# A change to a kernel

A Trainium2 kernel in raw Bass. Each change is traced through the code before it is run; then its result is given, and at the end why.

## The inputs

From the reference program:

~~~python
D_MODEL = 2048
BATCH = 1
SEQ = 256
DEPTH = 1
HEAD_DIM = 128
MIX_WIDTH = D_MODEL
ATTN_WIDTH = MIX_WIDTH // 2
GMLP_WIDTH = MIX_WIDTH - ATTN_WIDTH
ATTN_HEADS = ATTN_WIDTH // HEAD_DIM
KV_HEADS = max(1, ATTN_HEADS // 4)
Q_PER_KV = ATTN_HEADS // KV_HEADS
KV_WIDTH = KV_HEADS * HEAD_DIM
GMLP_HEAD_DIM = 128
GMLP_HEADS = GMLP_WIDTH // GMLP_HEAD_DIM
IN_WIDTH = ATTN_WIDTH + 2 * KV_WIDTH + 2 * GMLP_WIDTH
WINDOW = 128
BLOCK = 128
CHUNK = 128
ROPE_THETA = 500000.0
ROPE_DIM = HEAD_DIM // 4
N_GROUPS = 4
EXPERTS_PER_GROUP = 4
TOP_K = 2
D_EXPERT = D_MODEL // 2
N_MOD = 6
EPS = 1e-6
NEG_INF = -1e30
kernel_name = 'hybrid_swa_gmlp_hmoe_block'
_drawn_inputs = setup_inputs
def setup_inputs(seed: int = 0) -> dict:
    key = jax.random.key(seed)
    ks = jax.random.split(key, 24)
    f32 = jnp.float32
    def nrm(k, shape, scale):
        return jax.random.normal(k, shape, f32) * scale
    def gain(k, shape):
        return 1.0 + 0.02 * jax.random.normal(k, shape, f32)
    G, E, D, F = N_GROUPS, EXPERTS_PER_GROUP, D_MODEL, D_EXPERT
    x = nrm(ks[0], (BATCH, SEQ, D), 1.0)
    c = nrm(ks[1], (BATCH, D), 1.0)
    offset = jax.random.randint(ks[2], (BATCH, 1), 0, 4096, dtype=jnp.int32)
    positions = offset + jnp.arange(SEQ, dtype=jnp.int32)[None, :]
    return {
        'x': x,
        'c': c,
        'positions': positions,
        'w_ada': nrm(ks[3], (DEPTH, D, N_MOD * D), 0.5 * D ** -0.5),
        'b_ada': nrm(ks[4], (DEPTH, N_MOD * D), 0.02),
        'g_mix_pre': gain(ks[5], (DEPTH, D)),
        'g_mix_post': gain(ks[6], (DEPTH, D)),
        'w_in': nrm(ks[7], (DEPTH, D, IN_WIDTH), D ** -0.5),
        'sink_logits': nrm(ks[8], (DEPTH, ATTN_HEADS), 1.0),
        'gmlp_norm_g': gain(ks[9], (DEPTH, GMLP_HEADS, GMLP_HEAD_DIM)),
        'w_spatial': nrm(ks[10], (DEPTH, GMLP_HEADS, CHUNK, CHUNK), CHUNK ** -0.5),
        'b_spatial': gain(ks[11], (DEPTH, GMLP_HEADS, CHUNK)),
        'g_group_out': gain(ks[12], (DEPTH, MIX_WIDTH)),
        'w_out': nrm(ks[13], (DEPTH, MIX_WIDTH, D), MIX_WIDTH ** -0.5),
        'g_ffn_pre': gain(ks[14], (DEPTH, D)),
        'g_ffn_post': gain(ks[15], (DEPTH, D)),
        'w_router_group': nrm(ks[16], (DEPTH, D, G), D ** -0.5),
        'b_router_group': nrm(ks[17], (DEPTH, G), 0.01),
        'w_router_expert': nrm(ks[18], (DEPTH, D, G, E), D ** -0.5),
        'b_router_expert': nrm(ks[19], (DEPTH, G, E), 0.01),
        'w_gate': nrm(ks[20], (DEPTH, G, E, D, F), D ** -0.5),
        'w_up': nrm(ks[21], (DEPTH, G, E, D, F), D ** -0.5),
        'w_down': nrm(ks[22], (DEPTH, G, E, F, D), F ** -0.5),
    }
def setup_inputs(seed=0):
    import zlib
    import numpy as np
    out = dict(_drawn_inputs(seed))
    spreads = {}
    factors = {'g_mix_pre': 2.998,
     'g_mix_post': 3.081,
     'sink_logits': 64.0,
     'gmlp_norm_g': 8.0,
     'g_ffn_post': 25.512,
     'b_router_expert': 4.852,
     'b_spatial': 8.0,
     'b_router_group': 8.0}
    for name, (base, spread) in spreads.items():
        noise = np.random.default_rng([zlib.crc32(name.encode()), seed]).standard_normal(out[name].shape)
        drawn = base * np.exp(spread * noise) if base else spread * noise
        out[name] = jnp.asarray(drawn.astype(out[name].dtype))
    for name, factor in factors.items():
        out[name] = (out[name] * factor).astype(out[name].dtype)
    return out
~~~

## The kernel

This version passes the check below. Parts that the changes do not touch are left out, as marked.

~~~python
from contextlib import ExitStack
import numpy as np
import concourse.bass as bass
from concourse import mybir
F32 = mybir.dt.float32
I32 = mybir.dt.int32
ALU = mybir.AluOpType
ACT = mybir.ActivationFunctionType
AX = mybir.AxisListType
P = 128
SEQ, D = 256, 2048
TT = SEQ // P
KC = D // P
HEADS, KV, HD = 8, 2, 128
N_IN = 3584
O_K, O_V, O_U, O_G = 1024, 1280, 1536, 2560
GROUPS, EPG = 4, 4
E = GROUPS * EPG
FF = 1024
HALF = 1024
CH = 512
WIN = N_IN // CH
WOUT = D // CH
BLK = 64
BLOCKS = SEQ // BLK
CAP = BLK
MAX_EXTRA = (2 * SEQ - 1) // (CAP + 1)
SLOTS = 6
ROPE = HD // 4
HR = ROPE // 2
THETA = 500000.0
EPS = 1e-6
SCALE = HD ** -0.5
NEG = -1e30
FAR = 4096.0
MAGIC = 12582912.0
TWO_PI = (6.28125, 1.9340515136718750e-3, 1.2556659146735911e-6)
PI_SAFE = 3.1415925
SC1, SH1, GT1, GT2, SH2, SC2 = range(6)
MOD_COLUMN = {SH1: 0, SC1: 1, GT1: 2, SH2: 3, SC2: 4, GT2: 5}
HALVES = 12
PE_HALVES = (0, 1, 2, 3, 9)
T_GROUPS = ([("aT", n) for n in range(8)] + [("wsT", n) for n in range(2)]
# ... lines 44 to 47 left out
T_AT = {g: i for i, g in enumerate(T_GROUPS)}
class Steps:
    def __init__(self, engine, sem):
        self.engine, self.sem, self.n = engine, sem, 0
    def add(self, ins):
        ins.then_inc(self.sem, 1)
        self.n += 1
        return self.n
    def link(self, ins):
        self.engine.wait_ge(self.sem, self.add(ins))
def hybrid_block(nc, x, c, positions, w_ada, b_ada, g_mix_pre, g_mix_post, w_in, sink,
                 gmlp_g, w_spatial, b_spatial, g_group, w_out, g_ffn_pre, g_ffn_post,
                 w_rg, b_rg, w_re, b_re, w_gate, w_up, w_down, out):
    with ExitStack() as ctx:
        def sb(name, shape, dt=F32):
            return ctx.enter_context(nc.sbuf_tensor(name, shape, dt))
        def sem(name):
            return ctx.enter_context(nc.semaphore(name))
        ring = sb("ring", [P, SLOTS, 4096])
        X = sb("X", [P, 4096])
        Gt = sb("Gt", [P, 2, D])
        A = sb("A", [P, 4096])
        T = sb("T", [P, KC, SEQ])
        Z = sb("Z", [P, TT * N_IN])
        mod_rows = sb("mod_rows", [P, HALF])
        bias_rows = sb("bias_rows", [P, HALF])
        gain_rows = sb("gain_rows", [P, HALF])
        c_wide = sb("c_wide", [P, KC, 32])
        w_router = sb("w_router", [P, KC, GROUPS + E])
        ident = sb("ident", [P, P])
        rows4 = sb("rows4", [P, P])
        before = sb("before", [P, P])
# ... lines 80 to 83 left out
        av = A[:].rearrange("p (t d) -> p t d", t=TT)
        zv = Z[:].rearrange("p (t n) -> p t n", t=TT)
        hv = Z[:, 0:TT * D].rearrange("p (t d) -> p t d", t=TT)
# ... lines 87 to 90 left out
        G2, sh2 = X[:, 0:D], X[:, D:2 * D]
        kT = A[:, 0:512].rearrange("p (k s) -> p k s", k=KV)
        qT = A[:, 512:1536].rearrange("p (h s) -> p h s", h=HEADS)
        S = A[:, 1536:3584].rearrange("p (h s) -> p h s", h=HEADS)
        pT = [A[:, 3584:4096], A[:, 512:1024]]
        pT = [b.rearrange("p (h c s) -> p h c s", h=2, c=2) for b in pT]
        xT = X[:].rearrange("p (c s) -> p c s", c=KC)
# ... lines 98 to 102 left out
        y_gained = xv
        Y = T[:].rearrange("p c s -> p (c s)").rearrange("p (t d) -> p t d", t=TT)
        ZM = Z[:, 4096:7168]
        wpickT = ZM[:, 0:256]
        slot_id = ZM[:, 256:256 + BLOCKS * P].rearrange("p (b s) -> p b s", b=BLOCKS)
        route = ZM[:, 768:1536]
        items_f = ZM[0:1, 1536:1536 + 1024]
        mix_scratch = ZM[:, 2560:2560 + CH]
        ones = sb("ones", [P, P])
        inv_freq = sb("inv_freq", [P, HR])
        pos_i = sb("pos_i", [P, TT], I32)
        angle = sb("angle", [P, 2, TT, HR])
        turns = mod_rows[:, 0:2 * TT * HR].rearrange("p (a t n) -> p a t n", a=2, t=TT)
        sink_b = sb("sink_b", [P, HEADS])
        router_b = sb("router_b", [P, GROUPS + E])
        stats = sb("stats", [P, 96])
# ... lines 119 to 122 left out
        ps = ctx.enter_context(nc.psum_tensor("ps", [P, 8, CH], F32))
        flat = ps[:].rearrange("p b n -> p (b n)")
        ada_acc, ada_wide = flat[:, 0:1024], flat[:, 1024:2048]
        W0B, T0B = 4, 6
# ... lines 127 to 129 left out
        slot_free = [sem(f"slot_free{s}") for s in range(SLOTS)]
        chunk_in = [sem(f"chunk_in{s}") for s in range(2)]
        bias_in, gainrow_in = sem("bias_in"), sem("gainrow_in")
        constants = sem("constants")
        vec_chain, act_chain, pool_chain = sem("vec_chain"), sem("act_chain"), sem("pool_chain")
        c_silu, vec_ps, c_ready = sem("c_silu"), sem("vec_ps"), sem("c_ready")
        x_square = sem("x_square")
        rows_ready, wide_done, wide_out = sem("rows_ready"), sem("wide_done"), sem("wide_out")
        scaled, a_ready = sem("scaled"), sem("a_ready")
        fT_done, fT_out = sem("fT_done"), [sem("fT_out_vector"), sem("fT_out_scalar")]
        y_clear = sem("y_clear")
        t_done = sem("t_done")
        t_out = [sem("t_out_vector"), sem("t_out_scalar")]
        w_done, z_out = sem("w_done"), sem("z_out")
        trig_in, trig = sem("trig_in"), sem("trig")
        roped = sem("roped")
        bias_max, probs, pv_done, o_out = sem("bias_max"), sem("probs"), sem("pv_done"), sem("o_out")
        vn_ready, mixed_done, gated = sem("vn_ready"), sem("mixed_done"), sem("gated")
        y_square, y_ready = sem("y_square"), sem("y_ready")
        mix_square, h_ready, h_square, f_ready = (sem(n) for n in (
            "mix_square", "h_ready", "h_square", "f_ready"))
        logits_done, gap_ready, gap_exp = sem("logits_done"), sem("gap_ready"), sem("gap_exp")
        chosen, ranks_done, list_ready = sem("chosen"), sem("ranks_done"), sem("list_ready")
        pick_ready, gathered, xT_ready = sem("pick_ready"), sem("gathered"), sem("xT_ready")
        wpick_ready, wpickT_done, wpickT_ready = (sem(n) for n in (
            "wpick_ready", "wpickT_done", "wpickT_ready"))
        silu_ready, hid_ready = sem("silu_ready"), sem("hid_ready")
# ... lines 157 to 171 left out
        def ada_slot(s):
            return ring[:, s, :].rearrange("p (k n) -> p k n", k=4)
        def chunk_slot(s):
            return ring[:, s, :].rearrange("p (k n) -> p k n", k=8)
        def down_slot(s):
            return ring[:, s, :].rearrange("p (k n) -> p k n", k=2)
        USED = [HALVES] * 4 + [0, 0]
        FREED = [HALVES] * 4 + [WIN + WOUT, 1]
        def wait_products(eng, last, i):
            eng.wait_ge(slot_free[last % SLOTS], i * 2 + (FREED[last % SLOTS] + last // SLOTS + 1))
        GATHER_BANK = [0, 1, 2, 3, 4, 2, 3, 4]
        GATE_UP, DOWN = 7, 11
        block = ctx.enter_context(nc.Block())
        @block.sync
        def _(sp):
            for n in range(HALVES):
                col = D * MOD_COLUMN[n // 2] + HALF * (n % 2)
                for s in range(4):
                    if n:
                        sp.wait_ge(slot_free[s], n)
                    ahead = 4 * n + s - 4 * 5
                    if ahead >= 0:
# ... lines 194 to 201 left out
                if n // 2 in gain_of:
                    g = gain_of[n // 2][0:1, HALF * (n % 2):HALF * (n % 2 + 1)]
                    to = gain_rows[0:97:32, :] if n in PE_HALVES else gain_rows[:]
                    sp.dma_start(to, g.broadcast_to([to.shape[0], HALF])).then_inc(gainrow_in, 16)
            def load_expert(i, e):
                for q in range(12):
                    s = q % SLOTS
                    sp.wait_ge(slot_free[s], i * 2 + (FREED[s] + q // SLOTS))
                    if q == 5:
                        sp.wait_ge(w_done, TT * (WIN + WOUT))
                    if q < 8:
                        w = gate_d if q % 2 == 0 else up_d
                        src, dst = w[:, bass.ds(e, 1), 4 * (q // 2):4 * (q // 2) + 4, :], ada_slot(s)
                    else:
                        src, dst = down_d[:, bass.ds(e, 1), 2 * (q - 8):2 * (q - 8) + 2, :], down_slot(s)
                    sp.dma_start(dst.unsqueeze(1), src).then_inc(landed[s], 16)
            sp.wait_ge(chunk_in[1], 16 * (WIN + WOUT))
            with sp.Fori(0, E) as i:
# ... lines 220 to 256 left out
            def load_chunk(m, w_d, col):
                for half in range(2):
                    s = 4 + half
                    if m and half == 0:
                        pool.wait_ge(slot_free[4], m)
                    elif m:
                        pool.wait_ge(w_done, TT * m)
                    pool.dma_start(chunk_slot(s), w_d[:, 8 * half:8 * half + 8, col:col + CH]).then_inc(chunk_in[half], 16)
# ... lines 265 to 289 left out
        def _(act):
# ... lines 291 to 307 left out
            def wide(n):
                act.wait_ge(wide_done, n + 1)
                to = mod_to[n // 2][:, HALF * (n % 2):HALF * (n % 2 + 1)]
                nc.scalar.copy(to, ada_wide).then_inc(wide_out, 1)
            def t_group(name, n):
                g = T_AT[name, n]
                return g % 2 == 1, g
            def t_copy(name, n, to):
                odd, g = t_group(name, n)
                if odd:
                    act.wait_ge(t_done, g + 1)
                    src = ps[:, T0B + 1, :]
                    nc.scalar.copy(to, src).then_inc(t_out[1], 1)
            def z_chunk(m):
                for t in range(TT):
                    act.wait_ge(w_done, 2 * m + t + 1)
                    nc.scalar.activation(zv[:, t, CH * m:CH * m + CH], ps[:, W0B + t, :],
                                         ACT.Copy if m < 3 else ACT.Gelu).then_inc(z_out, 1)
# ... lines 326 to 335 left out
            act.wait_ge(scaled, 2)
            act.dma_start(gain_v, gmlp_g.rearrange("a h d -> a (h d)").broadcast_to([P, HEADS * HD])).then_inc(gain_in, 16)
            for n in range(2):
                t_copy("wsT", n, wsT[:, 4 * n:4 * n + 4, :])
# ... lines 340 to 349 left out
            def scores(t):
                for n in range(4):
                    t_copy(f"s{t}", n, S[:, 2 * n:2 * n + 2, :])
            def softmax(t):
                act.wait_ge(bias_max, t + 1)
                for h in range(HEADS):
                    ins = nc.scalar.activation(S[:, h, :], S[:, h, :], ACT.Exp, bias=stats[:, 16 + h:17 + h],
                                               scale=SCALE, accum_out=stats[:, 24 + h:25 + h])
                nc.scalar.activation(stats[:, 32:40], stats[:, 40:48], ACT.Exp).then_inc(probs, 1)
            def probs_out(t):
                for n in range(4):
                    odd, g = t_group(f"p{t}", n)
                    if odd and (n >= 2 or t):
                        act.wait_ge(pv_done, 4 * t + n - 1)
                    t_copy(f"p{t}", n, pT[n % 2])
# ... lines 365 to 377 left out
            for t in range(TT):
                nc.scalar.activation(A[:, 1536 + 1024 * t:2560 + 1024 * t], zv[:, t, 0:1024], ACT.Square,
                                     accum_out=stats[:, 48 + t:49 + t]).then_inc(y_square, 1)
            z_chunk(6)
            def yT_copy(n):
                odd, g = t_group("yT", n)
                if odd:
                    act.wait_ge(t_done, g + 1)
                    for k in range(2):
                        ins = nc.scalar.activation(T[:, 2 * n + k, :], ps[:, T0B + 1, SEQ * k:SEQ * k + SEQ], ACT.Copy,
                                                   scale=vec_cols[:, 16 + 2 * n + k:17 + 2 * n + k])
                    ins.then_inc(t_out[1], 1)
            for t in range(TT):
                act.wait_ge(gated, 3 + t)
                act.wait_ge(y_square, t + 1)
                nc.scalar.activation(A[:, 1536 + 1024 * t:2560 + 1024 * t], zv[:, t, O_U:O_U + 1024], ACT.Square,
                                     accum_out=stats[:, 50 + t:51 + t]).then_inc(y_square, 1)
                for n in (2 * t, 2 * t + 1):
                    yT_copy(n)
            for n in range(4, 8):
                yT_copy(n)
            for m in range(WOUT):
                if m != 2:
                    wide((9, 10, None, 11)[m])
                for t in range(TT):
                    act.wait_ge(w_done, 2 * (WIN + m) + t + 1)
                    if m or t:
                        act.wait_ge(mix_square, 2 * m + t)
                    nc.scalar.activation(mix_scratch, ps[:, W0B + t, :], ACT.Square,
                                         accum_out=stats[:, 56 + 4 * t + m:57 + 4 * t + m]).then_inc(mix_square, 1)
                    nc.scalar.copy(av[:, t, CH * m:CH * m + CH], ps[:, W0B + t, :]).then_inc(z_out, 1)
            def square_h(t):
                act.wait_ge(h_ready, t + 1)
                nc.scalar.activation(T[:, :, P * t:P * t + P], hv[:, t, :].rearrange("p (k s) -> p k s", k=KC), ACT.Square,
                                     accum_out=stats[:, 64 + t:65 + t]).then_inc(h_square, 1)
            def fT_copy(n):
                t = n // 4
                act.wait_ge(fT_done, n + 1)
                act.wait_ge(h_square, t + 1)
                nc.scalar.copy(T[:, 4 * (n % 4):4 * (n % 4) + 4, P * t:P * t + P],
                               ps[:, n % 4, :].rearrange("p (k s) -> p k s", k=4)).then_inc(fT_out[1], 1)
            square_h(0)
            fT_copy(0)
            fT_copy(1)
            square_h(1)
            fT_copy(2)
            fT_copy(3)
            fT_copy(5)
            fT_copy(7)
            act.wait_ge(gap_ready, 1)
            nc.scalar.activation(route[:, 200:210], route[:, 180:190], ACT.Exp).then_inc(gap_exp, 1)
            def gather_out(g, width):
                for u in range(8):
                    act.wait_ge(gathered, g * 8 + (u + 2))
                    nc.scalar.copy(xT[:, 2 * u:2 * u + 2, 0:width],
                                   ps[:, GATHER_BANK[u], 0:2 * width].rearrange("p (c s) -> p c s", c=2)).then_inc(xT_ready, 1)
            def expert(i):
                wait_products(act, GATE_UP, i)
                act.wait_ge(hid_ready, i + 1)
                nc.scalar.activation(silu_s, ps[:, 0, :], ACT.Silu).then_inc(silu_ready, 1)
                act.wait_ge(wpickT_done, i + 2)
                nc.scalar.copy(wpickT, ps[:, 7, 0:256]).then_inc(wpickT_ready, 1)
                wait_products(act, DOWN, i)
                nc.scalar.copy(down_s[:], flat[:, 2560:3584]).then_inc(down_ready, 1)
            for s in (wpickT_ready, down_ready):
                act.sem_inc(s, 1)
            with act.Fori(0, GROUPS) as g:
                gather_out(g, EPG * BLK)
                for m in range(EPG):
                    expert(g * EPG + m)
            act.wait_ge(list_ready, 1)
            n_extra = act.value_load(items[0:1, 0:1], min_val=0, max_val=MAX_EXTRA)
            with act.If(n_extra > 0):
# ... lines 451 to 453 left out
            for t in range(TT):
                act.wait_ge(summed, n_extra * 8 + (8 * E + 4 * t + 5))
                nc.scalar.activation(av[:, t, :], Y[:, t, :], ACT.Square,
                                     accum_out=stats[:, 68 + t:69 + t]).then_inc(out_square, 1)
        @block.vector
        def _(dve):
            ch = Steps(dve, vec_chain)
            V = nc.vector
            def rsqrt_mean(to, square_sum, n):
                w = to.shape[-1]
                v, y, t = (newton[:, 4 * k:4 * k + w] for k in range(3))
                ch.link(V.tensor_scalar(v, square_sum, 1.0 / n, EPS, ALU.mult, ALU.add))
                ch.link(V.tensor_scalar(y.bitcast(I32), v.bitcast(I32), 1, None, ALU.logical_shift_right))
                ch.link(V.tensor_scalar(y.bitcast(I32), y.bitcast(I32), -1.0, float(0x5f3759df), ALU.mult, ALU.add))
                for step in range(3):
                    ch.link(V.tensor_tensor(t, y, y, ALU.mult))
                    ch.link(V.scalar_tensor_tensor(t, t, -0.5, v, ALU.mult, ALU.mult))
                    last = V.scalar_tensor_tensor(y if step < 2 else to, t, 1.5, y, ALU.add, ALU.mult)
                    if step < 2:
                        ch.link(last)
                return last
            dve.wait_ge(vec_ps, 1)
            ch.link(V.tensor_copy(vec_cols[:], ps[:, 7, 0:40]))
            V.tensor_copy(c_wide[:], vec_cols[:, 0:16].unsqueeze(2).broadcast_to([P, KC, 32])).then_inc(c_ready, 1)
            dve.wait_ge(small_in, 7 * 16)
            dve.wait_ge(constants, 2)
# ... lines 480 to 495 left out
            def rows(n):
                kind = n // 2
                dve.wait_ge(slot_free[3], n + 1)
                dve.wait_ge(bias_in, 16 * (n + 1))
                if n:
# ... lines 501 to 511 left out
            def t_copy(name, n, to):
                g = T_AT[name, n]
                if g % 2 == 0:
                    dve.wait_ge(t_done, g + 1)
                    src = ps[:, T0B, :]
                    V.tensor_copy(to, src).then_inc(t_out[0], 1)
            def scale_half(h):
                dve.wait_ge(wide_out, h + 1)
                cols = slice(HALF * h, HALF * h + HALF)
                for t in range(TT):
                    ins = V.scalar_tensor_tensor(av[:, t, cols], xv[:, t, cols], stats[:, 2 + t:3 + t], G1[:, cols], ALU.mult, ALU.mult)
                ins.then_inc(scaled, 1)
            def shift_half(h):
                dve.wait_ge(wide_out, 3 + h)
                dve.wait_ge(scaled, h + 1)
                cols = slice(HALF * h, HALF * h + HALF)
                for t in range(TT):
                    ins = V.tensor_tensor(av[:, t, cols], av[:, t, cols], sh1[:, cols], ALU.add)
                ins.then_inc(a_ready, 1)
# ... lines 531 to 577 left out
            NQ = HEADS + KV
# ... lines 579 to 594 left out
            def scores(t):
                for n in range(4):
                    t_copy(f"s{t}", n, S[:, 2 * n:2 * n + 2, :])
                dve.wait_ge(t_out[0], (T_AT[f"s{t}", 3] + 2) // 2)
                dve.wait_ge(t_out[1], (T_AT[f"s{t}", 3] + 1) // 2)
                if t:
                    dve.wait_ge(probs, t)
                ch.link(V.tensor_reduce(stats[:, 8:16], S, AX.X, ALU.max))
                ch.link(V.scalar_tensor_tensor(stats[:, 8:16], stats[:, 8:16], SCALE, sink_b[:], ALU.mult, ALU.max))
                V.tensor_tensor(stats[:, 40:48], sink_b[:], stats[:, 8:16], ALU.subtract)
                V.tensor_scalar(stats[:, 16:24], stats[:, 8:16], -1.0, None, ALU.mult).then_inc(bias_max, 1)
            def probs_out(t):
                dve.wait_ge(probs, t + 1)
                ch.link(V.tensor_tensor(stats[:, 72:80], stats[:, 24:32], stats[:, 32:40], ALU.add))
                ch.link(V.reciprocal(stats[:, 80:88], stats[:, 72:80]))
                for n in range(4):
                    if T_AT[f"p{t}", n] % 2 == 0 and (n >= 2 or t):
                        dve.wait_ge(pv_done, 4 * t + n - 1)
                    t_copy(f"p{t}", n, pT[n % 2])
                dve.wait_ge(pv_done, 4 * t + 4)
                o = zv[:, t, 0:1024].rearrange("p (h d) -> p h d", d=HD)
                V.tensor_tensor(o, flat[:, CH * W0B:CH * W0B + 1024].rearrange("p (h d) -> p h d", d=HD),
                                stats[:, 80:88].unsqueeze(2).broadcast_to([P, HEADS, HD]), ALU.mult).then_inc(o_out, 1)
            scores(0)
            products(7, range(4))
# ... lines 620 to 658 left out
            def yT_copy(n):
                if T_AT["yT", n] % 2 == 0:
                    dve.wait_ge(t_done, T_AT["yT", n] + 1)
                    for k in range(2):
                        ins = V.tensor_scalar(T[:, 2 * n + k, :], ps[:, T0B, SEQ * k:SEQ * k + SEQ],
                                              vec_cols[:, 16 + 2 * n + k:17 + 2 * n + k], None, ALU.mult)
                    ins.then_inc(t_out[0], 1)
# ... lines 666 to 677 left out
            def mix_gain(m, t):
                dve.wait_ge(wide_out, 6)
                dve.wait_ge(z_out, 2 * (WIN + m) + t + 1)
                part = av[:, t, CH * m:CH * m + CH]
                ch.link(V.tensor_tensor(part, part, Gt[:, 0, CH * m:CH * m + CH], ALU.mult))
            for t in range(TT):
                mix_gain(0, t)
            products(11, range(4))
            for t in range(TT):
                mix_gain(1, t)
            for t in range(TT):
                mix_gain(2, t)
            dve.wait_ge(x2_in, 16)
            dve.wait_ge(wide_out, HALVES)
            for t in range(TT):
                mix_gain(3, t)
                dve.wait_ge(mix_square, 2 * WOUT - 1 + t)
                ch.link(V.tensor_reduce(stats[:, 4 + t:5 + t], stats[:, 56 + 4 * t:60 + 4 * t], AX.X, ALU.add))
                ch.link(rsqrt_mean(stats[:, 6 + t:7 + t], stats[:, 4 + t:5 + t], D))
                V.scalar_tensor_tensor(hv[:, t, :], av[:, t, :], stats[:, 6 + t:7 + t], hv[:, t, :], ALU.mult, ALU.add).then_inc(h_ready, 1)
                dve.wait_ge(h_ready, t + 1)
                ch.link(V.tensor_tensor(av[:, t, :], hv[:, t, :], G2, ALU.mult))
                dve.wait_ge(h_square, t + 1)
                ch.link(rsqrt_mean(stats[:, 66 + t:67 + t], stats[:, 64 + t:65 + t], D))
                V.scalar_tensor_tensor(av[:, t, :], av[:, t, :], stats[:, 66 + t:67 + t], sh2, ALU.mult, ALU.add).then_inc(f_ready, 1)
            for n in (4, 6):
                dve.wait_ge(fT_done, n + 1)
                V.tensor_copy(T[:, 4 * (n % 4):4 * (n % 4) + 4, P:2 * P],
                              ps[:, n % 4, :].rearrange("p (k s) -> p k s", k=4)).then_inc(fT_out[0], 1)
            def r3(at, n):
                return route[:, at:at + TT * n].rearrange("p (t n) -> p t n", t=TT)
            def r1(at):
                return route[:, at:at + TT]
            iota4 = route[:, 0:4].unsqueeze(1).broadcast_to([P, TT, 4])
            def over4(s):
                return s.unsqueeze(2).broadcast_to([P, TT, 4])
            def first_of(to, logits, top, work, at):
                ch.link(V.tensor_tensor(work, logits, over4(top), ALU.is_lt))
                ch.link(V.scalar_tensor_tensor(work, work, 100.0, iota4, ALU.mult, ALU.add))
                ch.link(V.tensor_reduce(at, work, AX.X, ALU.min))
                return V.tensor_tensor(to, iota4, over4(at), ALU.is_equal)
            L = r3(8, 20)
# ... lines 720 to 722 left out
            weighted = route[:, 96:128].rearrange("p (t g e) -> p t g e", t=TT, g=GROUPS)
            esel2 = r3(130, 4)
            gaps = r3(180, 5)
            gexp = r3(200, 5)
            dve.wait_ge(logits_done, 1)
            dve.wait_ge(constants, 3)
            bias = router_b[:].unsqueeze(1).broadcast_to([P, TT, 20])
            ch.link(V.tensor_tensor(L, ps[:, W0B, 0:40].rearrange("p (t n) -> p t n", t=TT), bias, ALU.add))
            ch.link(V.tensor_reduce(gmax, L[:, :, 0:4], AX.X, ALU.max))
            V.tensor_tensor(gaps[:, :, 0:4], L[:, :, 0:4], over4(gmax), ALU.subtract)
            ch.link(first_of(pick_g, L[:, :, 0:4], gmax, work, at))
            for t in range(TT):
                ins = V.tensor_tensor(weighted[:, t], L[:, t, 4:20].rearrange("p (g e) -> p g e", g=GROUPS),
                                      pick_g[:, t].unsqueeze(2).broadcast_to([P, GROUPS, EPG]), ALU.mult)
# ... lines 737 to 774 left out
                def over_j(s):
                    return s.unsqueeze(1).broadcast_to([1, 7, 48])
# ... lines 777 to 800 left out
                ch.link(ins)
            def picks(g, experts, ids):
                dve.wait_ge(gathered, g * 8 + 1)
                for m, e in enumerate(experts):
                    for t in range(TT):
                        ins = V.tensor_scalar(pick[:, t, BLK * m:BLK * m + BLK], ids[:, 0:BLK],
                                              rank[:, bass.ds(e + 16 * t, 1)], None, ALU.is_equal)
                ins.then_inc(pick_ready, 1)
            def add(i, n):
                t, col = n // 4, CH * (n % 4)
                dve.wait_ge(spread, i * 8 + (n + 1))
                V.tensor_tensor(Y[:, t, col:col + CH], Y[:, t, col:col + CH], ps[:, 2 + n % 2, :], ALU.add).then_inc(summed, 1)
            def expert(i, e, ids, then=None):
                dve.wait_ge(wpickT_done, i + 1)
                for t in range(TT):
                    ins = V.tensor_scalar(wpick[:, t, :], ids, rank[:, bass.ds(e + 16 * t, 1)],
                                          combf[:, bass.ds(e + 16 * t, 1)], ALU.is_equal, ALU.mult)
                ins.then_inc(wpick_ready, 1)
                if then:
                    then()
                dve.wait_ge(silu_ready, i + 1)
                dve.wait_ge(hidT_done, i + 1)
                V.tensor_tensor(hid, silu_s, ps[:, 1, :], ALU.mult).then_inc(hid_ready, 1)
                for n in range(0 if then else 4):
                    add(i, n)
                dve.wait_ge(hidT_done, i + 2)
                dve.wait_ge(slot_free[5], i * 2 + 1)
                V.tensor_copy(bias_rows[:, 0:CH], ps[:, 4, :]).then_inc(hidT_ready, 1)
                for n in range(4, 4 if then else 8):
                    add(i, n)
                if not then:
                    dve.wait_ge(summed, i * 8 + 9)
            def group(g, then=None):
                picks(g, [g * EPG + m for m in range(EPG)], slot_id[:, 0, :])
                if then:
                    weigh()
                for m in range(EPG):
                    expert(g * EPG + m, g * EPG + m, slot_id[:, 0, :], then if m == 0 else None)
# ... lines 839 to 864 left out
        def _(pe):
            M = nc.tensor
            def t_bank(name, n):
                g = T_AT[name, n]
                if g >= 2:
                    pe.wait_ge(t_out[g % 2], g // 2)
                return ps[:, T0B + g % 2, :]
            pe.wait_ge(constants, 2)
            pe.wait_ge(c_silu, 1)
            pe.wait_ge(vec_in, 2 * 16)
            M.transpose(ps[:, 7, 0:40], vec_rows, ident[0:40, 0:40]).then_inc(vec_ps, 1)
            def ada(n):
                for s in range(4):
# ... lines 878 to 883 left out
                    for cc in range(2):
                        for j in range(4):
                            ins = M.matmul(ada_acc[32 * j:32 * j + 32, CH * cc:CH * cc + CH], c_wide[:, 4 * s + j, :],
                                           ada_slot(s)[:, j, CH * cc:CH * cc + CH], start=(s == 0), stop=(s == 3))
                    ins.then_inc(slot_free[s], 1)
                    if s == 0 and 0 < n < 4:
                        widen(n - 1)
            def widen(n):
                pe.wait_ge(rows_ready, n + 1)
                if n:
                    pe.wait_ge(wide_out, n)
                lhs = rows4 if n in PE_HALVES else ones
                for cc in range(2):
                    ins = M.matmul(ada_wide[:, CH * cc:CH * cc + CH], lhs[:], mod_rows[:, CH * cc:CH * cc + CH], start=True, stop=True)
                ins.then_inc(wide_done, 1)
            def transposes(name, n, blocks):
                bank = t_bank(name, n)
                for k, src in enumerate(blocks):
                    ins = M.transpose(bank[:, P * k:P * k + P], src, ident[:])
                ins.then_inc(t_done, 1)
            def project(m):
                for half in range(2):
                    pe.wait_ge(chunk_in[half], 16 * (m + 1))
                    for t in range(TT):
                        if half == 0 and m:
                            pe.wait_ge(z_out, 2 * m - 1 + t)
                        for k in range(8):
                            kk = 8 * half + k
                            ins = M.matmul(ps[:, W0B + t, :], T[:, kk, P * t:P * t + P], chunk_slot(4 + half)[:, k, :],
                                           start=(kk == 0), stop=(kk == KC - 1))
                        if half == 0 and t == TT - 1:
                            ins.then_inc(slot_free[4], 1)
                        elif half == 1:
                            ins.then_inc(w_done, 1)
# ... lines 918 to 937 left out
            def q_tile(t):
                pe.wait_ge(roped, TT)
                for n in range(2):
                    transposes(f"q{t}", n, [zv[:, t, HD * h:HD * h + HD] for h in range(4 * n, 4 * n + 4)])
# ... lines 942 to 956 left out
                def pv(n):
                    g = T_AT[f"p{t}", n]
                    pe.wait_ge(t_out[g % 2], g // 2 + 1)
                    if n == 0:
                        pe.wait_ge(z_out, 2 * (5 + t))
                    for k in range(2):
                        h = 2 * n + k
                        v0 = O_V + HD * (h // (HEADS // KV))
                        for kc in range(2):
                            ins = M.matmul(ps[:, W0B + h // 4, HD * (h % 4):HD * (h % 4) + HD], pT[n % 2][:, k, kc, :],
                                           zv[:, kc, v0:v0 + HD], start=(kc == 0), stop=(kc == 1))
                    ins.then_inc(pv_done, 1)
# ... lines 969 to 1008 left out
            widen(10)
            project(WIN + 1)
            project(WIN + 2)
            widen(11)
            project(WIN + 3)
            pe.sem_inc(slot_free[5], 1)
            for t in range(TT):
                pe.wait_ge(f_ready, t + 1)
                for n in range(4):
                    if t:
                        pe.wait_ge(fT_out[1], n + 1)
                    for j in range(4):
                        ins = M.transpose(ps[:, n, P * j:P * j + P], av[:, t, 4 * n + j:D:KC], ident[:])
                    ins.then_inc(fT_done, 1)
                if t == 0:
                    pe.wait_ge(fT_out[1], 4)
                    pe.wait_ge(z_out, 2 * (WIN + WOUT))
                else:
                    pe.wait_ge(fT_out[0], 2)
                    pe.wait_ge(fT_out[1], 6)
                for k in range(KC):
                    ins = M.matmul(ps[:, W0B, 20 * t:20 * t + 20], T[:, k, P * t:P * t + P], w_router[:, k, :],
                                   start=(k == 0), stop=(k == KC - 1))
            ins.then_inc(logits_done, 1)
            mem = [route[:, 220 + 16 * t:236 + 16 * t] for t in range(TT)]
            pe.wait_ge(chosen, 1)
            rb = ps[:, W0B + 1, :]
            M.matmul(rb[:, 0:16], before[:], mem[0], start=True, stop=True)
            M.matmul(rb[:, 16:32], ones[:], mem[0], start=True, stop=False)
            M.matmul(rb[:, 16:32], before[:], mem[1], start=False, stop=True).then_inc(ranks_done, 1)
            M.matmul(ps[:, T0B, 0:16], ones[:], mem[0], start=True, stop=False)
            M.matmul(ps[:, T0B, 0:16], ones[:], mem[1], start=False, stop=True).then_inc(ranks_done, 1)
            def gather(g, u, width):
                if u >= 5:
                    pe.wait_ge(xT_ready, g * 8 + (u - 2))
                for c in range(2):
                    k = 2 * u + c
                    for t in range(TT):
                        ins = M.matmul(ps[:, GATHER_BANK[u], width * c:width * c + width], av[:, t, P * k:P * k + P],
                                       pick[:, t, 0:width], start=(t == 0), stop=(t == TT - 1))
                ins.then_inc(gathered, 1)
            def spread_part(i, n):
                t, col = n // 4, CH * (n % 4)
                h, cc = col // 1024, col % 1024
                if n >= 1:
                    pe.wait_ge(summed, i * 8 + n)
                else:
                    pe.wait_ge(wpickT_ready, i + 1)
                    pe.wait_ge(down_ready, i + 1)
                    pe.wait_ge(summed, i * 8 + 1)
                M.matmul(ps[:, 2 + n % 2, :], wpickT[64 * h:64 * h + 64, P * t:P * t + P],
                         down_s[64 * h:64 * h + 64, cc:cc + CH], start=True, stop=True).then_inc(spread, 1)
            def expert(i, g, m, width, first=False):
                if m == 0:
                    pe.wait_ge(pick_ready, g + 1)
                    if not first:
                        pe.wait_ge(summed, i * 8 + 1)
                    for u in range(4):
                        gather(g, u, width)
                for q in range(8):
                    s, n = q % SLOTS, q // 2
                    if m == 0 and q in (2, 4):
                        for u in (q + 2, q + 3):
                            gather(g, u, width)
                    if m == 0 and q % 2 == 0:
                        pe.wait_ge(xT_ready, g * 8 + (2 * n + 2))
                    pe.wait_ge(landed[s], i * 32 + 16 * (USED[s] + q // SLOTS + 1))
                    for j in range(4):
                        k = 4 * n + j
                        for h in range(2):
                            ins = M.matmul(ps[64 * h:64 * h + 64, q % 2, :], xT[:, k, BLK * m:BLK * m + BLK],
                                           ada_slot(s)[:, j, CH * h:CH * h + CH], start=(k == 0), stop=(k == KC - 1))
                    ins.then_inc(slot_free[s], 1)
                for n in range(0 if first else 4):
                    spread_part(i, n)
                pe.wait_ge(hid_ready, i + 2)
                for t in range(4):
                    ins = M.transpose(ps[:, 4, P * t:P * t + P], hid[:, P * t:P * t + P], ident[:])
                ins.then_inc(hidT_done, 1)
                for n in range(4, 4 if first else 8):
                    spread_part(i, n)
                pe.wait_ge(wpick_ready, i + 1)
                for t in range(TT):
                    ins = M.transpose(ps[:, 7, P * t:P * t + P], wpick[:, t, :], ident[:])
                ins.then_inc(wpickT_done, 1)
                pe.wait_ge(hidT_ready, i + 1)
                for q in range(8, 12):
                    s = q % SLOTS
                    pe.wait_ge(landed[s], i * 32 + 16 * (USED[s] + q // SLOTS + 1))
                    for j in range(2):
                        k = 2 * (q - 8) + j
                        w = hidT[:, k % 4, 64 * (k // 4):64 * (k // 4) + 64]
                        for cc in range(2):
                            for h in range(2):
                                ins = M.matmul(ps[64 * h:64 * h + 64, 5 + cc, :], w,
                                               down_slot(s)[:, j, 1024 * h + CH * cc:1024 * h + CH * cc + CH],
                                               start=(k == 0), stop=(k == 7))
                    ins.then_inc(slot_free[s], 1)
            for s in (gathered, wpickT_done, hidT_done):
                pe.sem_inc(s, 1)
# ... lines 1109 to 1121 left out
_INS = ['x', 'c', 'positions', 'w_ada', 'b_ada', 'g_mix_pre', 'g_mix_post', 'w_in', 'sink_logits',
        'gmlp_norm_g', 'w_spatial', 'b_spatial', 'g_group_out', 'w_out', 'g_ffn_pre', 'g_ffn_post',
        'w_router_group', 'b_router_group', 'w_router_expert', 'b_router_expert', 'w_gate', 'w_up', 'w_down']
def kernel(**inputs):
# ... lines 1126 to 1131 left out
    for name in _INS:
        a = _np.ascontiguousarray(inputs[name])
        arrays[f"in_{name}"] = a
        args.append(nc.dram_tensor(f"in_{name}", a.shape, _mybir.dt.from_np(a.dtype), kind="ExternalInput").ap())
    args.append(nc.dram_tensor("out_0", (1, 256, 2048), _mybir.dt.float32, kind="ExternalOutput").ap())
# ... lines 1137 to 1140 left out
~~~

## The check

Each version is built for the chip and then run in the instruction-level simulator with its race detector on. The run must end, and the outputs must be finite and agree with the reference within bounds. A version can fail by a data race, a semaphore race, a deadlock, NaN or inf, wrong values, a read of memory that it has not written, or a refusal by the build. The simulator fills memory that was never written with NaN and refuses most reads of bytes that still belong to an earlier tile. The race detector takes semaphore waits and drains, with what follows from them, as order. Queue order serves between TensorE's matmuls and transposes, except in the row-tile case below; on another engine it does not order a compute instruction's write after an earlier compute instruction's read, whatever the distance. It also counts as data races, when nothing orders them, two engines on one PSUM bank and 32-partition quadrant, reads included; two matmuls from different row tiles of one tiling mode into one bank and quadrant; and two Pool instructions in which different Q7 cores both read or both write the same 16 partitions, the cores being counted from each operand's start partition. A wait on an engine's compute instruction covers its earlier compute instructions. Most reads of SBUF or PSUM bytes last written under another tensor's name are refused, padding included.

## Change 1, to the kernel above

~~~diff
--- before.py
+++ after.py
@@ -106,6 +106,14 @@
         wpickT = ZM[:, 0:256]
         slot_id = ZM[:, 256:256 + BLOCKS * P].rearrange("p (b s) -> p b s", b=BLOCKS)
         route = ZM[:, 768:1536]
+        scale_pk, shift_pk = route[:, 320:336], route[:, 336:352]
+        mod_cols = route[:, 352:384]
+        mod_blocks = route[0:32, 384:512]
+        shift_part = route[:, 512:532]
+        fold = route[:, 532:564]
+        logit_bias = route[:, 564:584]
+        router_wide = c_wide
+        logit_parts = mod_rows[:, 0:TT * P].rearrange("p (t s) -> p t s", t=TT)
         items_f = ZM[0:1, 1536:1536 + 1024]
         mix_scratch = ZM[:, 2560:2560 + CH]
         ones = sb("ones", [P, P])
@@ -136,7 +144,7 @@
         x_square = sem("x_square")
         rows_ready, wide_done, wide_out = sem("rows_ready"), sem("wide_done"), sem("wide_out")
         scaled, a_ready = sem("scaled"), sem("a_ready")
-        fT_done, fT_out = sem("fT_done"), [sem("fT_out_vector"), sem("fT_out_scalar")]
+        hT_done, hT_out = sem("hT_done"), [sem("hT_out_vector"), sem("hT_out_scalar")]
         y_clear = sem("y_clear")
         t_done = sem("t_done")
         t_out = [sem("t_out_vector"), sem("t_out_scalar")]
@@ -146,8 +154,10 @@
         bias_max, probs, pv_done, o_out = sem("bias_max"), sem("probs"), sem("pv_done"), sem("o_out")
         vn_ready, mixed_done, gated = sem("vn_ready"), sem("mixed_done"), sem("gated")
         y_square, y_ready = sem("y_square"), sem("y_ready")
-        mix_square, h_ready, h_square, f_ready = (sem(n) for n in (
-            "mix_square", "h_ready", "h_square", "f_ready"))
+        mix_square, h_ready, h_square = (sem(n) for n in ("mix_square", "h_ready", "h_square"))
+        mod_in, router_ready, cols_done, cols_ready = (sem(n) for n in (
+            "mod_in", "router_ready", "cols_done", "cols_ready"))
+        parts_done, parts_ready = sem("parts_done"), sem("parts_ready")
         logits_done, gap_ready, gap_exp = sem("logits_done"), sem("gap_ready"), sem("gap_exp")
         chosen, ranks_done, list_ready = sem("chosen"), sem("ranks_done"), sem("list_ready")
         pick_ready, gathered, xT_ready = sem("pick_ready"), sem("gathered"), sem("xT_ready")
@@ -397,8 +407,8 @@
             for n in range(4, 8):
                 yT_copy(n)
             for m in range(WOUT):
-                if m != 2:
-                    wide((9, 10, None, 11)[m])
+                if m < 2:
+                    wide(9 + m)
                 for t in range(TT):
                     act.wait_ge(w_done, 2 * (WIN + m) + t + 1)
                     if m or t:
@@ -406,31 +416,35 @@
                     nc.scalar.activation(mix_scratch, ps[:, W0B + t, :], ACT.Square,
                                          accum_out=stats[:, 56 + 4 * t + m:57 + 4 * t + m]).then_inc(mix_square, 1)
                     nc.scalar.copy(av[:, t, CH * m:CH * m + CH], ps[:, W0B + t, :]).then_inc(z_out, 1)
+                if m == 2:
+                    wide(11)
+                    act.wait_ge(wide_out, HALVES)
+                    act.dma_start(scale_pk.unsqueeze(0), G2[0:1, :].rearrange("o (p k) -> o p k", k=KC)).then_inc(mod_in, 16)
+                    act.dma_start(shift_pk.unsqueeze(0), sh2[0:1, :].rearrange("o (p k) -> o p k", k=KC)).then_inc(mod_in, 16)
+                    act.dma_start(mod_blocks.unsqueeze(0), X[0:1, :].rearrange("o (k p) -> o k p", p=P)).then_inc(mod_in, 16)
             def square_h(t):
                 act.wait_ge(h_ready, t + 1)
-                nc.scalar.activation(T[:, :, P * t:P * t + P], hv[:, t, :].rearrange("p (k s) -> p k s", k=KC), ACT.Square,
-                                     accum_out=stats[:, 64 + t:65 + t]).then_inc(h_square, 1)
-            def fT_copy(n):
-                t = n // 4
-                act.wait_ge(fT_done, n + 1)
-                act.wait_ge(h_square, t + 1)
-                nc.scalar.copy(T[:, 4 * (n % 4):4 * (n % 4) + 4, P * t:P * t + P],
-                               ps[:, n % 4, :].rearrange("p (k s) -> p k s", k=4)).then_inc(fT_out[1], 1)
+                nc.scalar.activation(av[:, t, :], hv[:, t, :], ACT.Square, accum_out=stats[:, 64 + t:65 + t]).then_inc(h_square, 1)
+            def hT_copy(n):
+                act.wait_ge(hT_done, n + 1)
+                nc.scalar.copy(T[:, 4 * (n % 4):4 * (n % 4) + 4, P * (n // 4):P * (n // 4) + P],
+                               ps[:, n % 4, :].rearrange("p (k s) -> p k s", k=4)).then_inc(hT_out[1], 1)
+            for n in range(4):
+                hT_copy(n)
             square_h(0)
-            fT_copy(0)
-            fT_copy(1)
+            hT_copy(5)
+            hT_copy(7)
             square_h(1)
-            fT_copy(2)
-            fT_copy(3)
-            fT_copy(5)
-            fT_copy(7)
             act.wait_ge(gap_ready, 1)
             nc.scalar.activation(route[:, 200:210], route[:, 180:190], ACT.Exp).then_inc(gap_exp, 1)
             def gather_out(g, width):
                 for u in range(8):
                     act.wait_ge(gathered, g * 8 + (u + 2))
-                    nc.scalar.copy(xT[:, 2 * u:2 * u + 2, 0:width],
-                                   ps[:, GATHER_BANK[u], 0:2 * width].rearrange("p (c s) -> p c s", c=2)).then_inc(xT_ready, 1)
+                    for c in range(2):
+                        k = 2 * u + c
+                        ins = nc.scalar.activation(xT[:, k, 0:width], ps[:, GATHER_BANK[u], width * c:width * c + width],
+                                                   ACT.Identity, bias=mod_cols[:, 16 + k:17 + k], scale=mod_cols[:, k:k + 1])
+                    ins.then_inc(xT_ready, 1)
             def expert(i):
                 wait_products(act, GATE_UP, i)
                 act.wait_ge(hid_ready, i + 1)
@@ -441,6 +455,7 @@
                 nc.scalar.copy(down_s[:], flat[:, 2560:3584]).then_inc(down_ready, 1)
             for s in (wpickT_ready, down_ready):
                 act.sem_inc(s, 1)
+            act.wait_ge(cols_ready, 1)
             with act.Fori(0, GROUPS) as g:
                 gather_out(g, EPG * BLK)
                 for m in range(EPG):
@@ -687,23 +702,35 @@
                 mix_gain(1, t)
             for t in range(TT):
                 mix_gain(2, t)
+            dve.wait_ge(slot_free[3], 10)
+            ch.link(V.memset(router_wide[:], 0.0))
+            V.tensor_reduce(fold, ident[:].rearrange("p (g e) -> p e g", g=4), AX.X, ALU.add)
+            dve.wait_ge(mod_in, 3 * 16)
+            V.tensor_tensor(router_wide[:, :, 0:GROUPS + E], w_router[:], scale_pk.unsqueeze(2).broadcast_to([P, KC, GROUPS + E]), ALU.mult)
+            shifted = X[:, 0:KC * (GROUPS + E)].rearrange("p (k e) -> p k e", k=KC)
+            ch.link(V.tensor_tensor(shifted, w_router[:], shift_pk.unsqueeze(2).broadcast_to([P, KC, GROUPS + E]), ALU.mult))
+            V.tensor_reduce(shift_part, shifted.rearrange("p k e -> p e k"), AX.X, ALU.add).then_inc(router_ready, 1)
             dve.wait_ge(x2_in, 16)
-            dve.wait_ge(wide_out, HALVES)
             for t in range(TT):
                 mix_gain(3, t)
                 dve.wait_ge(mix_square, 2 * WOUT - 1 + t)
                 ch.link(V.tensor_reduce(stats[:, 4 + t:5 + t], stats[:, 56 + 4 * t:60 + 4 * t], AX.X, ALU.add))
                 ch.link(rsqrt_mean(stats[:, 6 + t:7 + t], stats[:, 4 + t:5 + t], D))
                 V.scalar_tensor_tensor(hv[:, t, :], av[:, t, :], stats[:, 6 + t:7 + t], hv[:, t, :], ALU.mult, ALU.add).then_inc(h_ready, 1)
-                dve.wait_ge(h_ready, t + 1)
-                ch.link(V.tensor_tensor(av[:, t, :], hv[:, t, :], G2, ALU.mult))
-                dve.wait_ge(h_square, t + 1)
-                ch.link(rsqrt_mean(stats[:, 66 + t:67 + t], stats[:, 64 + t:65 + t], D))
-                V.scalar_tensor_tensor(av[:, t, :], av[:, t, :], stats[:, 66 + t:67 + t], sh2, ALU.mult, ALU.add).then_inc(f_ready, 1)
+            def parts_copy(t):
+                dve.wait_ge(parts_done, t + 1)
+                V.tensor_copy(logit_parts[:, t, :], ps[:, W0B + t, 0:P]).then_inc(parts_ready, 1)
+            parts_copy(0)
             for n in (4, 6):
-                dve.wait_ge(fT_done, n + 1)
+                dve.wait_ge(hT_done, n + 1)
                 V.tensor_copy(T[:, 4 * (n % 4):4 * (n % 4) + 4, P:2 * P],
-                              ps[:, n % 4, :].rearrange("p (k s) -> p k s", k=4)).then_inc(fT_out[0], 1)
+                              ps[:, n % 4, :].rearrange("p (k s) -> p k s", k=4)).then_inc(hT_out[0], 1)
+            parts_copy(1)
+            dve.wait_ge(cols_done, 2)
+            V.tensor_copy(mod_cols, ps[:, T0B + 1, 0:32]).then_inc(cols_ready, 1)
+            ch.link(V.tensor_tensor(logit_bias, ps[:, T0B + 1, 32:52], router_b[:], ALU.add))
+            dve.wait_ge(h_square, TT)
+            ch.link(rsqrt_mean(stats[:, 66:68], stats[:, 64:66], D))
             def r3(at, n):
                 return route[:, at:at + TT * n].rearrange("p (t n) -> p t n", t=TT)
             def r1(at):
@@ -726,8 +753,9 @@
             gexp = r3(200, 5)
             dve.wait_ge(logits_done, 1)
             dve.wait_ge(constants, 3)
-            bias = router_b[:].unsqueeze(1).broadcast_to([P, TT, 20])
-            ch.link(V.tensor_tensor(L, ps[:, W0B, 0:40].rearrange("p (t n) -> p t n", t=TT), bias, ALU.add))
+            for t in range(TT):
+                ins = V.scalar_tensor_tensor(L[:, t, :], ps[:, T0B, 64 + 20 * t:84 + 20 * t], stats[:, 66 + t:67 + t], logit_bias, ALU.mult, ALU.add)
+            ch.link(ins)
             ch.link(V.tensor_reduce(gmax, L[:, :, 0:4], AX.X, ALU.max))
             V.tensor_tensor(gaps[:, :, 0:4], L[:, :, 0:4], over4(gmax), ALU.subtract)
             ch.link(first_of(pick_g, L[:, :, 0:4], gmax, work, at))
@@ -804,7 +832,7 @@
                 for m, e in enumerate(experts):
                     for t in range(TT):
                         ins = V.tensor_scalar(pick[:, t, BLK * m:BLK * m + BLK], ids[:, 0:BLK],
-                                              rank[:, bass.ds(e + 16 * t, 1)], None, ALU.is_equal)
+                                              rank[:, bass.ds(e + 16 * t, 1)], stats[:, 66 + t:67 + t], ALU.is_equal, ALU.mult)
                 ins.then_inc(pick_ready, 1)
             def add(i, n):
                 t, col = n // 4, CH * (n % 4)
@@ -1012,23 +1040,32 @@
             widen(11)
             project(WIN + 3)
             pe.sem_inc(slot_free[5], 1)
-            for t in range(TT):
-                pe.wait_ge(f_ready, t + 1)
+            pe.wait_ge(mod_in, 3 * 16)
+            M.transpose(ps[:, T0B + 1, 0:32], mod_blocks, ident[0:32, 0:32]).then_inc(cols_done, 1)
+            pe.wait_ge(router_ready, 1)
+            M.matmul(ps[:, T0B + 1, 32:52], ones[:], shift_part, start=True, stop=True).then_inc(cols_done, 1)
+            for t in range(TT):
+                pe.wait_ge(h_ready, t + 1)
                 for n in range(4):
                     if t:
-                        pe.wait_ge(fT_out[1], n + 1)
+                        pe.wait_ge(hT_out[1], n + 1)
                     for j in range(4):
-                        ins = M.transpose(ps[:, n, P * j:P * j + P], av[:, t, 4 * n + j:D:KC], ident[:])
-                    ins.then_inc(fT_done, 1)
+                        ins = M.transpose(ps[:, n, P * j:P * j + P], hv[:, t, 4 * n + j:D:KC], ident[:])
+                    ins.then_inc(hT_done, 1)
                 if t == 0:
-                    pe.wait_ge(fT_out[1], 4)
+                    pe.wait_ge(hT_out[1], 4)
                     pe.wait_ge(z_out, 2 * (WIN + WOUT))
                 else:
-                    pe.wait_ge(fT_out[0], 2)
-                    pe.wait_ge(fT_out[1], 6)
+                    pe.wait_ge(hT_out[0], 2)
+                    pe.wait_ge(hT_out[1], 6)
                 for k in range(KC):
-                    ins = M.matmul(ps[:, W0B, 20 * t:20 * t + 20], T[:, k, P * t:P * t + P], w_router[:, k, :],
-                                   start=(k == 0), stop=(k == KC - 1))
+                    g = k % 4
+                    ins = M.matmul(ps[32 * g:32 * g + 32, W0B + t, 0:P], router_wide[:, k, :], T[:, k, P * t:P * t + P],
+                                   start=(k < 4), stop=(k >= KC - 4))
+                ins.then_inc(parts_done, 1)
+            for t in range(TT):
+                pe.wait_ge(parts_ready, t + 1)
+                ins = M.matmul(ps[:, T0B, 64 + 20 * t:84 + 20 * t], logit_parts[:, t, :], fold[:, 0:GROUPS + E], start=True, stop=True)
             ins.then_inc(logits_done, 1)
             mem = [route[:, 220 + 16 * t:236 + 16 * t] for t in range(TT)]
             pe.wait_ge(chosen, 1)
@@ -1044,7 +1081,7 @@
                 for c in range(2):
                     k = 2 * u + c
                     for t in range(TT):
-                        ins = M.matmul(ps[:, GATHER_BANK[u], width * c:width * c + width], av[:, t, P * k:P * k + P],
+                        ins = M.matmul(ps[:, GATHER_BANK[u], width * c:width * c + width], hv[:, t, P * k:P * k + P],
                                        pick[:, t, 0:width], start=(t == 0), stop=(t == TT - 1))
                 ins.then_inc(gathered, 1)
             def spread_part(i, n):
~~~

### Trace

1. The diff in order.
 - `route` gains views 320:336, 336:352, 352:384, `[0:32, 384:512]`, 512:532, 532:564 and 564:584. `router_wide` aliases `c_wide`, and `logit_parts` aliases `mod_rows[:, 0:256]`.
 - Semaphores: fT becomes hT, `f_ready` goes, and `mod_in`, `router_ready`, `cols_*`, `parts_*` come.
 - ACT: `wide(11)` moves to the end of m=2, followed by three DMAs. `square_h` writes `av`, and `gather_out` applies scale and bias.
 - DVE: it builds router weights, drops the f computation, copies parts, copies columns and scales `pick`.
 - PE: column transpose in bank 7, router partials in banks 4 and 5, fold in bank 6, and gather reads `hv`.

2. Algebra. Before: f = h·r·G2 + sh2. Logits become r·Σ h·(G2·w) + Σ sh2·w + b. The `scalar_tensor_tensor` on L computes exactly psum·`stats[66+t]` + `logit_bias`. Transposes take `hv[:, t, 4n+j:D:KC]`, so chunk k on partition p is feature 16p+k. `scale_pk` uses `"o (p k) -> o p k"` with k=16, the same feature. `w_router` was paired with that order before, so the layouts agree.

3. Gather. Output chunk k comes from `hv[:, t, P*k:P*k+P]`, feature 128k+p. `mod_blocks` row k holds X[0, 128k:128k+128]; rows 0–15 are G2 and 16–31 sh2. Transposed, column k is scale and 16+k is bias, as `gather_out` uses. `pick` carries r, so the result is r·h·G2+sh2. An empty slot yields sh2 instead of 0, but its `wpick` weight is an equality with `ids` that nobody meets, so it spreads zero.

4. Fold. `ident` viewed `"p (g e) -> p e g"` with g=4, e=32 gives fold[p,e]=1 when p mod 32 = e. Partials sit at `ps[32*g:32*g+32, W0B+t, 0:P]`, k mod 4 = g; starts are k=0..3, one per quadrant, and stops k=12..15. The Trainium skill (PSUM) states that a starting matmul clears bits per bank and written quadrant, so these four groups do not disturb one another. All use K=128, so the row tile does not change. Columns 20:32 come from the memset zeros; `logit_parts` is fully defined.

5. Is `c_wide` still read when it is cleared? `PE_HALVES` ends at 9; `dve.wait_ge(slot_free[3], 10)` needs ten frees of slot 3, and load n of that slot waits for n frees. The tenth is therefore half 9's, by PE. Frees 11 and 12 cannot stand in for it, because their loads wait for it. The body of `products` is partly left out, but `PE_HALVES` and `lhs = rows4 if n in PE_HALVES` fit it. The memset is linked before the multiply.

6. Is X complete when the DMAs read it? `wide(11)` is followed by `act.wait_ge(wide_out, HALVES)`: 12 increments, its own last included. DVE writes `shifted` into X[:, 0:320] only after `mod_in` 48, so all three DMAs have landed. Later `xT` writes follow `router_ready`, PE and `gathered`.

7. Are the destinations in `route` free? Columns 320:584 are Z 5184:5448, the u part of t=1. Its readers were DVE's in-place gating and scaling, ACT squares and PE yT transposes. PE runs those before `project(WIN)`; ACT has waited `w_done` 20 by the end of m=2, and its own squares precede the `wide_out` wait. DVE's fold write follows `mix_gain(2, t)`, which waits `z_out` 19 and 20. `rank` and `combf` positions are left out; no printed offset meets the new ones.

8. The DMA destination has shape [1,128,16] through `unsqueeze(0)`, so partitions stand in dim 1 behind a size-one dim. The Trainium skill (DMA) warns that SBUF partitions come from dim 0 of the pattern. Does this mis-address? The leading dim holds one element, and the skill chooses engines by the slowest non-size-1 dim, which suggests such dims vanish. The page does not settle this exact form, so it remains open. The source is a legal row of partition 0.

9. Could the move of `wide(11)` deadlock? PE issues `widen(11)` after `project(WIN+2)` and before `project(WIN+3)`; ACT reaches it after m=2 copies, matching. `rows_ready` 12 precedes DVE's `mod_in` wait, where `wide_out` 12 was awaited before. PE waits `mod_in` only after `project(WIN+3)`, whose `z_out` waits are fed by ACT m=2 and m=3. No circle.

10. The tail order. ACT runs hT_copy 0–3, square 0, copies 5 and 7, square 1. DVE runs h for both t without ACT's squares, then parts 0, copies 4 and 6, parts 1. PE t=0 needs `hT_out[1]` 4 and `z_out` 22 (total 22); t=1 needs 2 and 6. The totals are reached. Deleted waits: `f_ready` gave banks 2 and 3 their order after `wide(11)`; now `mod_in` does. T is overwritten only after `hT_done`, which covers the projections.

11. Banks. DVE reads bank 4 while PE writes 0–3 or 5. Bank 6 is written after `parts_ready`; DVE may read bank 7 then. Later rank matmuls into 5 and 6 wait `chosen`. The K=32 transpose and the K=128 `ones` matmul in bank 7 are of different tiling modes, and the latter's clear leaves data intact. `cols_done` 2 precedes both DVE reads.

12. `square_h` writes `av[:, t, :]` after `h_ready` t+1, which rides on the DVE instruction that last reads it. In the tail and the gather PE no longer reads `av`. In the h loop, t=1 touches other halves of `av` and `hv`, and the Newton scratch steps are linked. The joint `rsqrt_mean` has width 2 and fits the 4-wide slices, after `h_square` 2.

13. Is `w_router` visible to DVE? `small_in` 7·16 is awaited near the top; the loads themselves are left out, so which transfers it counts is not shown. `mod_rows` was last read by `widen(11)`, before `parts_done`. `act.wait_ge(cols_ready, 1)` precedes every `mod_cols` read. `tensor_scalar` with two fp32 pointers is legal.

14. No printed line yields a fault. The riskiest new accesses are the `unsqueeze(0)` DMAs, whose order is closed by `mod_in` 48 but whose addressing rests on the size-one dim. Next is the reuse of `c_wide`, closed by `slot_free[3]` 10. The forecast is a pass.

Verdict before the run: it passes the check (chance of passing: 73 in 100).

### Result

The version was refused by the build.

~~~text
ValueError: I-644: neuron-cc cannot compile the DMA traced at kernel.py:422. Its destination access pattern on Z is [[1, 1], [7168, 128], [1, 16]] ([step, count] in elements, after Bass reshaped it to match the other side), starting at element 5184. Dim 0 has a step of 1, but dim 0 on SB visits partitions, which are 7168 elements apart in this tensor. To stay inside one partition, make that partition dim 0 with a count of 1 and put the steps in later dims, for example tile[p : p + 1, :].rearrange("o (a b) -> o a b", b=...). To visit several partitions, step a multiple of 7168 elements, or issue one DMA for each step of dim 0.
  line 1175, in kernel: r = _run(nc, [arrays], core_ids=[0])
~~~

## Trying a fix

Step 8 left this form open. I-644 names the first DMA's destination: `unsqueeze(0)` makes dim 0 `[1, 1]` and puts the 128 partitions, 7168 apart, in dim 1; 5184 is `scale_pk`. The other two DMAs repeat it. Matmuls against `ident[:, 0:1]` can supply every column without DMAs.

~~~diff
--- before.py
+++ after.py
@@ -109,5 +109,4 @@
         scale_pk, shift_pk = route[:, 320:336], route[:, 336:352]
         mod_cols = route[:, 352:384]
-        mod_blocks = route[0:32, 384:512]
         shift_part = route[:, 512:532]
         fold = route[:, 532:564]
@@ -156,6 +155,6 @@
         y_square, y_ready = sem("y_square"), sem("y_ready")
         mix_square, h_ready, h_square = (sem(n) for n in ("mix_square", "h_ready", "h_square"))
-        mod_in, router_ready, cols_done, cols_ready = (sem(n) for n in (
-            "mod_in", "router_ready", "cols_done", "cols_ready"))
+        router_ready, cols_done, cols_ready = (sem(n) for n in (
+            "router_ready", "cols_done", "cols_ready"))
         parts_done, parts_ready = sem("parts_done"), sem("parts_ready")
         logits_done, gap_ready, gap_exp = sem("logits_done"), sem("gap_ready"), sem("gap_exp")
@@ -419,8 +418,4 @@
                 if m == 2:
                     wide(11)
-                    act.wait_ge(wide_out, HALVES)
-                    act.dma_start(scale_pk.unsqueeze(0), G2[0:1, :].rearrange("o (p k) -> o p k", k=KC)).then_inc(mod_in, 16)
-                    act.dma_start(shift_pk.unsqueeze(0), sh2[0:1, :].rearrange("o (p k) -> o p k", k=KC)).then_inc(mod_in, 16)
-                    act.dma_start(mod_blocks.unsqueeze(0), X[0:1, :].rearrange("o (k p) -> o k p", p=P)).then_inc(mod_in, 16)
             def square_h(t):
                 act.wait_ge(h_ready, t + 1)
@@ -706,5 +701,6 @@
             ch.link(V.memset(router_wide[:], 0.0))
             V.tensor_reduce(fold, ident[:].rearrange("p (g e) -> p e g", g=4), AX.X, ALU.add)
-            dve.wait_ge(mod_in, 3 * 16)
+            dve.wait_ge(cols_done, 1)
+            ch.link(V.tensor_copy(route[:, 320:352], ps[:, T0B + 1, 52:84]))
             V.tensor_tensor(router_wide[:, :, 0:GROUPS + E], w_router[:], scale_pk.unsqueeze(2).broadcast_to([P, KC, GROUPS + E]), ALU.mult)
             shifted = X[:, 0:KC * (GROUPS + E)].rearrange("p (k e) -> p k e", k=KC)
@@ -1041,6 +1037,10 @@
             project(WIN + 3)
             pe.sem_inc(slot_free[5], 1)
-            pe.wait_ge(mod_in, 3 * 16)
-            M.transpose(ps[:, T0B + 1, 0:32], mod_blocks, ident[0:32, 0:32]).then_inc(cols_done, 1)
+            pe.wait_ge(wide_out, HALVES)
+            for k in range(2 * KC):
+                M.matmul(ps[:, T0B + 1, k:k + 1], X[:, P * k:P * k + P], ident[:, 0:1], start=True, stop=True)
+                ins = M.matmul(ps[:, T0B + 1, 52 + k:53 + k], X[:, D * (k // KC) + k % KC:D * (k // KC) + D:KC],
+                               ident[:, 0:1], start=True, stop=True)
+            ins.then_inc(cols_done, 1)
             pe.wait_ge(router_ready, 1)
             M.matmul(ps[:, T0B + 1, 32:52], ones[:], shift_part, start=True, stop=True).then_inc(cols_done, 1)
~~~

No refused DMA remains. Each matmul picks row 0 of X as a column; `wide_out` 12 orders the reads, `cols_done` 1 orders the copy and the overwrite of X, and `router_ready` keeps PE off bank 7 meanwhile. Columns 0:32, 32:52 and 52:84 are disjoint. The new risks are one-column matmuls and faults in left-out lines that the refusal hid, such as overlaps in `route`; a pass remains more likely. Chance of passing: 72 in 100.

The patched version passed the check.

The run confirms that the build accepts the version without the three DMAs and that the matmul columns are right and ordered; it was not run on a chip. The patch cures the fault, though no hunk was tested alone. It gives up an overlap: DVE's router weights now wait for PE to pass `project(WIN + 3)`. Keeping the DMAs with the destination's partitions in dim 0 is another place to mend.

## Why change 1 failed

The rule is in the Trainium skill (DMA engines): an SBUF-side pattern takes its partition from dim 0 only, and later steps apply inside that partition's row. A leading dim of count 1 is not dropped before the build's test. Before the change no such DMA was needed: DVE read `G2` and `sh2` in place, and `load_expert` adds its size-one dim by `unsqueeze(1)`, behind the partitions.

On a chip. The build refuses this version, so no program exists and nothing reaches a chip.

The trace in hindsight. Step 8 reached the right lines and asked the right question, then left it open, and step 14 still forecast a pass. Its "No printed line yields a fault" was false: the three `unsqueeze(0)` lines are printed in the diff. It quoted the dim 0 rule but leaned on "the slowest non-size-1 dim". That phrase belongs to the choice of how many SDMA engines carry a transfer, so "which suggests such dims vanish" had no support. "The page does not settle this exact form" was false too: the rule is stated for any SBUF-side pattern whose non-leading dim steps whole partitions, and this is one.

The printed code held a contrast that no step used. `load_expert` issues `sp.dma_start(dst.unsqueeze(1), src)`: it also adds a size-one dim, but at position 1, so partitions stay in dim 0. Writing out the new pattern by hand would have shown a dim 0 that does not step a row.

The numbers on which steps 5, 6, 7 and 9 rest hold: `slot_free[3]` 10, `wide_out` 12, `z_out` 19 and 20, and `Z` columns 5184:5448. One clause of step 9 was wrong: the `z_out` waits of `project(WIN + 3)` are for 19 and 20, which ACT's m=2 copies alone supply. The m=3 copies wait for that projection's `w_done`, so a wait on them there would have closed a circle. The conclusion that there is no circle stands. The `wide_out` count of step 6 also carries the patched version, where PE waits for it before it reads X. The trace named no second fault, and the run showed none.

To carry over. When a change adds a DMA with a reshaped SBUF side, write out its [step, count] list and check that dim 0 is the partition dim. A size-one dim put in front by `unsqueeze(0)` displaces it, though its count is 1.
